# A change to a kernel

A Trainium2 kernel in Tile. Each change is traced through the code before it is run; then its result is given, and at the end why.

## The inputs

From the reference program:

~~~python
D_MODEL = 1024
BATCH = 1
SEQ = 1024
DEPTH = 1
SSD_EXPAND = 2
D_INNER = SSD_EXPAND * D_MODEL
SSD_HEAD_DIM = 64
SSD_HEADS = D_INNER // SSD_HEAD_DIM
SSD_GROUPS = 4
SSD_HEADS_PER_GROUP = SSD_HEADS // SSD_GROUPS
SSD_STATE = 128
SSD_CONV = 4
SSD_CHUNK = 128
SSD_CONV_DIM = D_INNER + 2 * SSD_GROUPS * SSD_STATE
MLA_HEADS = 16
MLA_Q_LORA = 256
MLA_KV_LORA = 128
MLA_NOPE = 64
MLA_ROPE = 32
MLA_QK_DIM = MLA_NOPE + MLA_ROPE
MLA_V_DIM = 64
MLA_WIDTH = MLA_HEADS * MLA_V_DIM
ROPE_THETA = 10000.0
ATTN_Q_BLOCK = 128
D_FF = 2816
FFN_CONV = 3
NORM_EPS = 1e-6
OFF_Z = D_INNER
OFF_XBC = OFF_Z + SSD_CONV_DIM
OFF_DT = OFF_XBC + SSD_HEADS
OFF_QA = OFF_DT + MLA_Q_LORA
OFF_KVA = OFF_QA + MLA_KV_LORA
OFF_KR = OFF_KVA + MLA_ROPE
IN_COLS = OFF_KR + 2 * D_MODEL
kernel_name = "hybrid_ssd_mla_gated_convffn"
~~~

The reference program's inputs, by name, type and shape:

~~~text
x: float32 [1, 1024, 1024]
norm_mix_g: float32 [1, 1024]
w_in: float32 [1, 1024, 7616]
conv_ssd_w: float32 [1, 4, 3072]
conv_ssd_b: float32 [1, 3072]
dt_bias: float32 [1, 32]
a_log: float32 [1, 32]
d_skip: float32 [1, 32]
ssd_norm_g: float32 [1, 2048]
w_ssd_proj: float32 [1, 2048, 1024]
q_a_norm_g: float32 [1, 256]
w_uq: float32 [1, 256, 1536]
kv_a_norm_g: float32 [1, 128]
w_ukv: float32 [1, 128, 2048]
q_norm_g: float32 [1, 96]
k_norm_g: float32 [1, 96]
w_mla_proj: float32 [1, 1024, 1024]
gate_b: float32 [1, 2048]
w_o: float32 [1, 1024, 1024]
norm_ffn_g: float32 [1, 1024]
w_up: float32 [1, 1024, 5632]
conv_ffn_w: float32 [1, 3, 5632]
conv_ffn_b: float32 [1, 5632]
w_down: float32 [1, 2816, 1024]
~~~

## The kernel

This version passes the check below. Parts that the changes do not touch are left out, as marked.

~~~python
from contextlib import ExitStack
import numpy as np
import concourse.bass as bass
import concourse.tile as tile
from concourse import mybir
from concourse._compat import with_exitstack
F32 = mybir.dt.float32
F32R = mybir.dt.float32r
I32 = mybir.dt.int32
AF = mybir.ActivationFunctionType
ALU = mybir.AluOpType
AX = mybir.AxisListType
PSUM = bass.MemoryType.PSUM
P = 128
T = 1024
NT = T // P
D = 1024
KD = D // P
# ... lines 19 to 21 left out
GROUPS = 4
MH = 16
FFT = 22
# ... lines 25 to 28 left out
CG_GATEB = CG_CONVB + 24
CG_SSDG = CG_GATEB + 16
CG_DSKIP = CG_SSDG + 16
# ... lines 32 to 42 left out
NCOL = CG_KR + 32
# ... lines 44 to 47 left out
PACE = (
# ... lines 49 to 60 left out
def tile_hybrid_layer(ctx: ExitStack, tc: tile.TileContext, x, cols, cons, w_main, w_small, w_uq, w_ukv,
                      w_ssd, w_mla, w_o, w_up, w_down, out, pace=PACE):
    nc = tc.nc
    V, S, G, PE = nc.vector, nc.scalar, nc.gpsimd, nc.tensor
    const = ctx.enter_context(tc.tile_pool(name="const", bufs=1))
    dram = ctx.enter_context(tc.tile_pool(name="dram", bufs=1, space=bass.MemoryType.DRAM))
    wpool = ctx.enter_context(tc.tile_pool(name="wpool", bufs=2))
    lt = ctx.enter_context(tc.tile_pool(name="lt", bufs=3))
    hp = ctx.enter_context(tc.tile_pool(name="hp", bufs=16))
    pl = ctx.enter_context(tc.tile_pool(name="pl", bufs=2, space=PSUM))
# ... lines 71 to 78 stand in the diff
    x2_d = dram.tile([T, D], F32, name="x2_d")
    cl = const.tile([P, NCOL], F32, name="cl")
    cn = const.tile([P, NCON], F32, name="cn")
    ident = cn[:, CC_ID:CC_ID + 128]
    tri = cn[:, CC_TRI:CC_TRI + 128]
    ones = cn[:, CC_ONE:CC_ONE + 128]
    hgb = const.tile([P, 16], F32, name="hgb")
    hds = const.tile([P, 16], F32, name="hds")
    qg = const.tile([P, 1], F32, name="qg")
# ... lines 88 to 91 left out
    def col(c):
        return cl[:, c:c + 1]
    def hs_(half):
        return slice(half * 512, half * 512 + 512)
    def rsqrt_mean(dst, ss, n):
# ... lines 97 to 100 left out
        V.tensor_scalar(dst.bitcast(I32), v.bitcast(I32), 1, None, op0=ALU.logical_shift_right)
        V.tensor_scalar(dst.bitcast(I32), dst.bitcast(I32), -1.0, float(0x5F3759DF), op0=ALU.mult, op1=ALU.add)
        for _ in range(3):
# ... lines 104 to 114 left out
    def raw_load(src, k, s, raw):
        nc.sync.dma_start(out=raw, in_=src[k * P:(k + 1) * P, s])
        return raw
    def ordered_split(raw):
        t = act_tile()
        a, v = last(mybir.EngineType.Activation), last(mybir.EngineType.DVE)
        S.copy(t[:, 0, :], raw)
        behind(a)
        V.tensor_sub(t[:, 1, :], raw, t[:, 0, :].bitcast(F32))
        behind(v)
        return t
    def split(raw, hi, lo, eng=None):
        S.copy(hi, raw)
        (eng or V).tensor_sub(lo, raw, hi.bitcast(F32))
    w_eng = [G]
    def load_split(src, n, hi, lo):
        raw = wpool.tile([P, 512], F32, name="wraw", bufs=2)[:, 0:n]
        nc.sync.dma_start(out=raw, in_=src)
        split(raw, hi, lo, w_eng[0])
    def load_w(src, shape):
        hi = wpool.tile(shape, F32R, name="whi")
        lo = wpool.tile(shape, F32R, name="wlo")
        n = shape[1] // 2
        for j in range(2):
            s = slice(j * n, (j + 1) * n)
            flat = "p a b -> p (a b)"
            load_split(src[:, s, :].rearrange(flat), 512, hi[:, s, :].rearrange(flat), lo[:, s, :].rearrange(flat))
        return hi, lo
    def mm3(ps, a, b, first, last, **more):
        (ah, al), (bh, bl) = a, b
        PE.matmul(ps, lhsT=ah, rhs=bh, start=first, stop=False, **more)
# ... lines 146 to 173 stand in the diff
    def act_tile():
        return hp.tile([P, 2, 512], F32R, name="h")
    def load_act(src, r0, s):
        raw = lt.tile([P, 512], F32, name="lt")
        nc.sync.dma_start(out=raw, in_=src[r0:r0 + P, s])
        t = act_tile()
        split(raw, t[:, 0, :], t[:, 1, :])
        return t
    def steps(ws, acts, ps, ks, n):
        for k in ks:
            hi, lo = ws[k // KD]
            mm3(ps, (hi[:, k % KD, :], lo[:, k % KD, :]), (acts[k][:, 0, :], acts[k][:, 1, :]), k == 0, k == n - 1)
            yield True
    def lin_tile():
        return pl.tile([P, 512], F32, name="lin")
    def drain(gens):
        for g in gens:
            for _ in g:
# ... lines 192 to 194 left out
    def advance(n):
        while n > 0 and background:
            r = next(background[0], None)
            if r is None:
                background.pop(0)
            elif not r:
# ... lines 201 to 207 left out
    def flush(left=0):
        while len(background) > left:
            for _ in background[0]:
                assert _
            background.pop(0)
    def norm(tiles, outs, pool, ss=None, junk=None, group=1, alternate=None):
        for i0 in range(0, 4, group):
            st = pool.tile([P, 4, group], F32, name="nst")
            for i in range(group):
                if ss is not None:
                    V.tensor_reduce(st[:, 0, i:i + 1], ss[:, i0 + i, :], axis=AX.X, op=ALU.add)
                elif i % 2:
# ... lines 220 to 223 left out
                yield
            v, r, a = st[:, 1, :], st[:, 2, :], st[:, 3, :]
            V.tensor_scalar(v, st[:, 0, :], 1.0 / D, EPS, op0=ALU.mult, op1=ALU.add)
            V.tensor_scalar(r.bitcast(I32), v.bitcast(I32), 1, None, op0=ALU.logical_shift_right)
            V.tensor_scalar(r.bitcast(I32), r.bitcast(I32), -1.0, float(0x5F3759DF), op0=ALU.mult, op1=ALU.add)
            yield
            for _ in range(3):
# ... lines 231 to 233 left out
                yield
# ... lines 235 to 261 left out
    def gate_tile(ct):
        w = gate0[0] if ct == 0 else load_w(w_main[40 + ct], [P, KD, P])
        for half in range(2):
# ... lines 265 to 268 left out
            gt = lt.tile([P, 512], F32, name="lt")
# ... lines 270 to 276 left out
    staged = []
# ... lines 278 to 281 left out
    def z_tiles(*cts):
        ws = [load_w(w_main[ct], [P, KD, P]) for ct in cts]
        i = 0
        for half in range(2):
# ... lines 286 to 298 left out
                zt = lt.tile([P, 512], F32, name="lt")
# ... lines 300 to 307 left out
    bp = bctx.enter_context(tc.tile_pool(name="bp", bufs=1))
    bps = bctx.enter_context(tc.tile_pool(name="bps", bufs=2, space=PSUM))
    with tc.tile_pool(name="ap", bufs=2) as apool, tc.tile_pool(name="bls", bufs=4, space=PSUM) as bls:
# ... lines 311 to 314 left out
        ws = [(bp.tile([P, 2, 448], F32R, name="shi", bufs=4), bp.tile([P, 2, 448], F32R, name="slo", bufs=4))
# ... lines 316 to 318 left out
        nc.sync.dma_start(out=cl[:, 0:CG_CONVW], in_=cols[:, 0:CG_CONVW])
        nc.sync.dma_start(out=cn, in_=cons[:, 0:NCON])
        raws = []
        def small_load(k):
            raws.append(apool.tile([P, 448], F32, name="wsraw", bufs=3) if k % 5 > 1 else
                        wpool.tile([P, 512], F32, name="wraw", bufs=2)[:, 0:448])
            nc.sync.dma_start(out=raws[k], in_=w_small[:, k, :])
# ... lines 326 to 329 left out
        nc.sync.dma_start(out=cl[:, CG_CONVW:NCOL], in_=cols[:, CG_CONVW:NCOL])
        def small_split(k):
            hi, lo = ws[k // 2]
            S.copy(hi[:, k % 2, :], raws[k])
            G.tensor_sub(lo[:, k % 2, :], raws[k], hi[:, k % 2, :].bitcast(F32))
            if k + 5 < KD:
                small_load(k + 5)
        ss = bp.tile([P, 2, NT], F32, name="lss")
        def small(half, k, banks):
            hi, lo = ws[k // 2]
            for i in range(4):
                tk = slice(i * P, (i + 1) * P)
                mm3(banks[i][:, :448], (h[half][k][:, 0, tk], h[half][k][:, 1, tk]), (hi[:, k % 2, :], lo[:, k % 2, :]),
                    k == 0, k == KD - 1)
        for _ in range(WARM):
            PE.transpose(bps.tile([P, 512], F32, name="tps")[:, 0:P], ident, ident)
        n0, n1 = [norm(xs[i:i + 4], xs[i:i + 4], apool, junk=sq, group=4) for i in (0, 4)]
        for _ in range(4):
# ... lines 348 to 350 left out
        for half in range(2):
            tiles = xs[4 * half:4 * half + 4]
            banks = [bls.tile([P, 512], F32, name="bl") for _ in range(4)]
            for k in range(KD):
                if half:
                    fill()
                h[half].append(transposed(tiles, k, CG_MIX, bps))
                if not half:
                    for _ in range(1 if 1 < k < 6 else 2):
                        next(n1)
                    if k + 1 < KD:
                        small_split(k + 1)
                    else:
                        gate0.append(load_w(w_main[40], [P, KD, P]))
# ... lines 365 to 370 left out
            small(half, KD - 1, banks)
            if not half:
                drain([n1])
                fill()
            for i in range(4):
                t = 4 * half + i
                S.copy(sm[:, t, :], banks[i][:, :448])
                junk = bp.tile([P, 384], F32, name="ljunk", bufs=1)
                S.activation(junk[:, 0:256], sm[:, t, 32:288], AF.Square, accum_out=ss[:, 0, t:t + 1])
                S.activation(junk[:, 256:384], sm[:, t, 288:416], AF.Square, accum_out=ss[:, 1, t:t + 1])
            if not half:
# ... lines 382 to 389 stand in the diff
    rsqrt_mean(rr[:, 1, :], ss[:, 1, :], 128)
    for half in range(2):
        ts_ = slice(4 * half, 4 * half + 4)
        V.tensor_tensor(sm[:, ts_, 32:288], sm[:, ts_, 32:288],
                        rr[:, 0, ts_].unsqueeze(2).broadcast_to([P, 4, 256]), op=ALU.mult)
        V.tensor_tensor(sm[:, ts_, 288:416], sm[:, ts_, 288:416],
                        rr[:, 1, ts_].unsqueeze(2).broadcast_to([P, 4, 128]), op=ALU.mult)
    for half in range(2):
        for b in range(3):
# ... lines 399 to 402 left out
            s = hs_(half)
# ... lines 404 to 406 left out
            V.scalar_tensor_tensor(dl, ps, g, dh.bitcast(F32), op0=ALU.mult, op1=ALU.subtract)
# ... lines 408 to 413 left out
    for tab, c0 in ((rq, CG_QR), (rk, CG_KR)):
        g1 = cl[:, c0:c0 + 16].unsqueeze(1).broadcast_to([P, NT, 16])
        g2 = cl[:, c0 + 16:c0 + 32].unsqueeze(1).broadcast_to([P, NT, 16])
        G.tensor_tensor(tab[:, 0], cos, g1, op=ALU.mult)
        G.tensor_tensor(tab[:, 1], sin, g2, op=ALU.mult)
        G.tensor_tensor(tab[:, 2], sin, g1, op=ALU.mult)
        G.tensor_tensor(tab[:, 3], cos, g2, op=ALU.mult)
    kr = sm[:, :, 416:448]
    sq = bq.tile([P, NT, 32], F32, name="krsq")
    V.tensor_tensor(sq, kr, kr, op=ALU.mult)
    V.tensor_reduce(krs, sq, axis=AX.X, op=ALU.add)
    tmp = bq.tile([P, NT, 16], F32, name="krtmp")
    G.tensor_tensor(krr[:, :, 0:16], kr[:, :, 0:16], rk[:, 0], op=ALU.mult)
    G.tensor_tensor(tmp, kr[:, :, 16:32], rk[:, 1], op=ALU.mult)
    G.tensor_tensor(krr[:, :, 0:16], krr[:, :, 0:16], tmp, op=ALU.subtract)
    G.tensor_tensor(krr[:, :, 16:32], kr[:, :, 0:16], rk[:, 2], op=ALU.mult)
    G.tensor_tensor(tmp, kr[:, :, 16:32], rk[:, 3], op=ALU.mult)
    G.tensor_tensor(krr[:, :, 16:32], krr[:, :, 16:32], tmp, op=ALU.add)
# ... lines 432 to 434 left out
    V.tensor_tensor(v, sm[:, :, 0:32], cl[:, CG_DTB:CG_DTB + 32].unsqueeze(1).broadcast_to([P, NT, 32]),
                    op=ALU.add)
    V.tensor_scalar(e, v, -1.0, None, op0=ALU.mult)
    V.tensor_tensor(e, e, v, op=ALU.min)
    S.activation(e, e, AF.Exp)
    V.tensor_scalar(u, e, 2.0, None, op0=ALU.add)
    V.reciprocal(u, u)
    V.tensor_tensor(e, e, u, op=ALU.mult)
    V.tensor_tensor(u, e, e, op=ALU.mult)
# ... lines 444 to 446 left out
    V.scalar_tensor_tensor(dtt, dtt, 1.0, e, op0=ALU.add, op1=ALU.mult)
    V.tensor_scalar(v, v, 0.0, None, op0=ALU.max)
    V.scalar_tensor_tensor(dtt, dtt, 2.0, v, op0=ALU.mult, op1=ALU.add)
    ea = bq.tile([P, HEADS], F32, name="ea")
    S.activation(ea, cl[:, CG_ALOG:CG_ALOG + 32], AF.Exp)
# ... lines 452 to 464 left out
    V.tensor_scalar(dtt, dtt, 0.5, None, op0=ALU.mult)
# ... lines 466 to 468 left out
    for half in range(2):
# ... lines 470 to 476 left out
    with tc.tile_pool(name="cp", bufs=2) as cp, tc.tile_pool(name="pss", bufs=4, space=PSUM) as pss, \
            tc.tile_pool(name="psv", bufs=2, space=PSUM) as psv:
# ... lines 479 to 489 left out
        def qkv_steps(pr):
            lo = cp.tile([P, 640], F32R, name="wql", bufs=1)
# ... lines 492 to 559 left out
        def maxima(pr, half, hd):
# ... lines 561 to 576 left out
            mc = mcol[hd][:, 0:P:32]
# ... lines 578 to 587 left out
        def key_block(pr, half, j, hd, accs):
# ... lines 589 to 599 left out
            if j == 0:
                accs.append(cp.tile([P, 512], F32, name="acc"))
# ... lines 602 to 610 left out
        def output(pr, half, accs, pv):
# ... lines 612 to 620 left out
            r0 = 4 * (2 * pr + half)
# ... lines 622 to 637 left out
        def attention():
# ... lines 639 to 652 left out
            units = 0
# ... lines 654 to 691 left out
    with tc.tile_pool(name="dp", bufs=2) as dp, tc.tile_pool(name="psx", bufs=1, space=PSUM) as psx, \
            tc.tile_pool(name="psy", bufs=1, space=PSUM) as psy:
# ... lines 694 to 697 left out
        for raw in craws:
# ... lines 699 to 776 left out
        def ssd_state(g, c, inp, st):
            hs = slice(8 * g, 8 * g + 8)
            _, _, _, xde, bt = inp
# ... lines 780 to 789 left out
        def ssd_output(g, c, inp, st):
            abc, seg, xdt, _, _ = inp
# ... lines 792 to 804 left out
            if (g, c) != (GROUPS - 2, NT - 1):
# ... lines 806 to 809 left out
            V.scalar_tensor_tensor(x[:, :, cs], zts.pop(0), 0.5, x[:, :, cs], op0=ALU.mult, op1=ALU.mult)
        sums = {}
        squared = [None]
        def ssd_squares(g, c):
            if c % 4 == 0:
                sums[g, c // 4] = dp.tile([P, 512], F32, name="sqs")
            sq = dp.tile([P, 4, P], F32, name="sq_", bufs=1)
            S.activation(sq, chan[g][:, :, c * P:(c + 1) * P], AF.Square)
            G.tensor_tensor(sq[:, 0:2, :], sq[:, 0:2, :], sq[:, 2:4, :], op=ALU.add)
            G.tensor_tensor(sums[g, c // 4][:, (c % 4) * P:(c % 4 + 1) * P], sq[:, 0, :], sq[:, 1, :], op=ALU.add)
            squared[0] = behind(None)
        def ssd_steps(g):
            st = None
            nxt = ssd_inputs(g, 0)
            yield
            for c in range(NT):
                inp = nxt
                nst = None
                if c < NT - 1:
# ... lines 829 to 831 left out
                    yield
                    nxt = ssd_inputs(g, c + 1)
                    yield
# ... lines 835 to 838 left out
                yield
        def ssd_finish(g, half):
            x, s = chan[g], hs_(half)
            if half:
                ssd_squares(g, NT - 1)
                yield
            np_ = psy.tile([P, 512], F32, name="np_")
            for i in range(4):
                PE.matmul(np_[:, i:i + 1], lhsT=sums[g, half][:, i * P:(i + 1) * P], rhs=ones[:, 0:1],
                          start=True, stop=True)
            rr = dp.tile([P, 4], F32, name="grr")
            rsqrt_mean(rr, np_[:, 0:4], 512)
            yield
            yield
            np_ = psy.tile([P, 512], F32, name="np_")
            for i in range(4):
                PE.transpose(np_[:, i * P:(i + 1) * P], rr[:, i:i + 1].broadcast_to([P, P]), ident)
            for j in range(4):
# ... lines 857 to 884 stand in the diff
        def normalize(n):
            if stores:
                nc.sync.dma_start(out=stores[0][0], in_=stores[0][1])
                stores.pop()
            if loaded:
                raw, rb, dst = loaded.pop()
                G.tensor_tensor(raw, raw, rb, op=ALU.mult)
                behind(squared[0])
                stores.append((dst, raw))
            if n < 16:
                k, s = n // 2, hs_(n % 2)
# ... lines 896 to 898 left out
                for hd in range(2):
                    r0 = 4 * (2 * k + n % 2) + 2 * hd
                    nc.sync.dma_start(out=rb[64 * hd:64 * hd + 64, :],
                                      in_=l_d[r0:r0 + 2, :].rearrange("a b -> (a b)").partition_broadcast(64))
                loaded.append((raw, rb, at_d[k * P:(k + 1) * P, s]))
        def mla_tiles():
            at1 = []
            count = [0]
            def at1_step(j):
                if j % 4 == 2 and 6 <= j < 38:
                    at1.append(ordered_split(staged.pop(0)))
                if j % 4 == 0 and j < 32:
                    staged.append(raw_load(at_d, j // 4, hs_(1), lt.tile([P, 512], F32, name="lt")))
            def y_step(j):
                if 8 <= j < 16 and j % 2 == 0:
                    ya0[j // 2 - 4] = ordered_split(staged.pop(0))
                if 25 <= j:
                    ya0[j - 21] = ordered_split(staged.pop(0))
                if j < 24 and j % 2 == 0:
                    k = j // 2
# ... lines 919 to 925 stand in the diff
                gt = dp.tile([P, 512], F32, name="rb", bufs=3) if n % 5 < 3 else \
                    dp.tile([P, T], F32, name="chan", bufs=4)[:, 0:512]
                ps = lin_tile()
                for k, _ in enumerate(steps([w], (at, at1)[half], ps, range(KD), KD)):
                    if k == 2:
                        nc.gpsimd.dma_start(out=gt, in_=g_d[(8 + ct) * P:(9 + ct) * P, s])
                    if side:
                        side(count[0])
                    count[0] += 1
                    yield True
                V.scalar_tensor_tensor(gt, gt, 1.0, ps, op0=ALU.add, op1=ALU.mult)
                nc.sync.dma_start(out=m_d[ct * P:(ct + 1) * P, s], in_=gt)
            for ct in range(4):
                w = load_w(w_mla[ct], [P, KD, P])
# ... lines 940 to 942 left out
                    behind(name)
                yield from one(w, ct, 0, at1_step)
            for ct in range(4, 8):
                w = load_w(w_mla[ct], [P, KD, P])
                for half in range(2):
                    yield from one(w, ct, half, at1_step)
            count[0] = 0
            for ct in range(4):
# ... lines 951 to 957 stand in the diff
                for kk in range(KD):
                    while ya0[quarter_k(kk, 0)] is None:
                        yield False
                    quarter_step(ps, ws[i], ya0[quarter_k(kk, 0)], kk, True)
                    yield True
        abc_load(0)
        ls = dp.tile([P, P], F32, name="bt")
        lv = l_d.rearrange("r (c t) -> (r c) t", t=P)
        for n, _ in enumerate(conv_group(0)):
# ... lines 967 to 975 left out
        background.append(z_tiles(11))
        fins = []
        for g in range(GROUPS):
            if g + 1 < GROUPS:
# ... lines 980 to 984 left out
            for u, _ in enumerate(ssd_steps(g)):
                advance((u + 1) * n // 23 - u * n // 23)
                if (u % 2 or u == 0) and fins and next(fins[0], 0) == 0:
                    fins.pop(0)
                if u % 3 == 1 and (g < 2 or g == 2 and u < 5):
                    normalize(8 * g + u // 3)
                if u == 14:
                    fins.append(ssd_finish(g, 0))
            fins.append(ssd_finish(g, 1))
            if g + 1 < GROUPS:
                flush(1 if g < 2 else 0)
                later()
                if g == GROUPS - 2:
                    z_load((g + 1) * NT)
        w_eng[0] = V
        background.append(first_products())
        while fins:
            advance(4)
            if next(fins[0], 0) == 0:
                fins.pop(0)
# ... lines 1005 to 1008 left out
    up = upctx.enter_context(tc.tile_pool(name="up", bufs=1))
    tpctx = ExitStack()
    flat = "p a b -> p (a b)"
# ... lines 1012 to 1014 left out
    def w_raw(q, name=None):
        q.r1 = up.tile([P, KD, P], F32, name="ur1", bufs=2)
        q.r2 = up.tile([P, KD, P], F32, name="ur2", bufs=2)
        for raw, j in ((q.r1, q.j), (q.r2, FFT + q.j)):
# ... lines 1019 to 1021 left out
    def w_tiles(n, wide=True):
        if n < 2:
            return wpool.tile([P, KD, P], F32R, name="whi"), wpool.tile([P, KD, P], F32R, name="wlo")
        k = KD if wide else 4
        return (ux[0].tile([P, k, P], F32R, name=f"xhi{n}", bufs=1), ux[0].tile([P, k, P], F32R, name=f"xlo{n}", bufs=1))
    def w_split(raw, hl, eng):
        hi, lo = [t[:, 0:raw.shape[1], :].rearrange(flat) for t in hl]
        r = raw.rearrange(flat)
        S.copy(hi, r)
        eng.tensor_sub(lo, r, hi.bitcast(F32))
        return hl
    def w_first(q):
        q.a = w_split(q.r1, w_tiles(0), G)
    def w_sums(q, t=None, eng=G):
        q.s = t or up.tile([P, KD, P], F32, name="us", bufs=1)
        eng.tensor_tensor(q.s[:, 0:4, :], q.r2[:, 0:4, :], q.r2[:, 4:8, :], op=ALU.add)
        eng.tensor_tensor(q.s[:, 4:8, :], q.s[:, 0:4, :], q.r1[:, 0:4, :], op=ALU.subtract)
        if eng is G:
            w_sums_last(q, eng)
    def w_sums_last(q, eng):
        eng.tensor_tensor(q.r2[:, 0:4, :], q.r1[:, 0:4, :], q.r2[:, 0:4, :], op=ALU.subtract)
        eng.tensor_tensor(q.r1[:, 4:8, :], q.r1[:, 4:8, :], q.s[:, 4:8, :], op=ALU.subtract)
    def w_second(q, eng=None):
        q.b = w_split(q.s, w_tiles(1), eng or G)
# ... lines 1046 to 1052 left out
    with tc.tile_pool(name="ep", bufs=2) as ep:
        x2b = []
        with tc.tile_pool(name="em", bufs=2) as em:
# ... lines 1056 to 1068 left out
            def quarter(name, i, v, t, eng):
                hi, lo = [t[:, n, :].rearrange("p (i c) -> p i c", c=P) for n in range(2)]
                S.copy(hi, v)
                eng.tensor_sub(lo, v, hi.bitcast(F32))
                BQ[name][i] = t
            pairs = [Pair() for _ in range(3)]
# ... lines 1075 to 1077 left out
            def hp_tiles():
                return [act_tile().rearrange("p a (b c) -> p (a b) c", c=P) for _ in range(2)]
            def gates(ct, half):
                gt = em.tile([P, 512], F32, name="gt")
                nc.sync.dma_start(out=gt, in_=g_d[ct * P:(ct + 1) * P, hs_(half)])
                mt = em.tile([P, 512], F32, name="mt")
                nc.sync.dma_start(out=mt, in_=m_d[ct * P:(ct + 1) * P, hs_(half)])
                return gt, mt
            def merged(t, hl):
                hi, lo = hl[:, 0, :], hl[:, 1, :]
# ... lines 1088 to 1183 stand in the diff
                nc.sync.dma_start(out=bigs[half], in_=x[hs_(half), :].rearrange("(i p) c -> p i c", p=P))
            ms = ma + ml
            for half in range(2):
                s = hs_(half)
                if half:
                    m12 = [merged(mr[i], em.tile([P, 2, 512], F32R, name="mu", bufs=4)) for i in range(4)]
                    ms = m12 + m22
                    x0 = [x2b[0][:, i, :] for i in range(4)]
                    drain([norm(x0, x0, ep, x2ss[0], group=4)])
                big = bigs[half]
                x2b.append(big)
                sq4 = ep.tile([P, 4, 2], F32, name="sq4")
                x2ss.append(sq4)
                slot = 0
                nq = 0
                for ch in range(2):
                    banks = [bank6() for _ in range(4)]
# ... lines 1201 to 1208 stand in the diff
                            raw = wpool.tile([P, 512], F32, name="wraw", bufs=2)
                            nc.sync.dma_start(out=raw.rearrange("p (b c) -> p b c", c=256),
                                              in_=w_o[2 * ch:2 * ch + 2, n // 4, :, n % 4, :].rearrange("b p c -> p b c"))
                            split(raw, wh[:, k, :], wl[:, k, :], w_eng[0])
                        if not half and ch and n_ > 1:
                            if n_ == 2:
                                m22 = []
# ... lines 1216 to 1222 stand in the diff
                            w_sums(q, act_tile().rearrange("p a (b c) -> p (a b) c", c=P).bitcast(F32) if n_ else None)
                        if half and (ch, n_) == (1, 3):
                            q2.a = hp_tiles()
                            for n in range(2):
                                c = slice(n * 512, n * 512 + 512)
                                load_split(w_up[2][:, 4 * n:4 * n + 4, :].rearrange(flat), 512,
                                           q2.a[0].rearrange(flat)[:, c], q2.a[1].rearrange(flat)[:, c])
                        for i in range(4):
                            tk = slice(i * P, (i + 1) * P)
                            for k in range(2):
                                m = ms[2 * kp + k]
                                mm3(banks[i], (m[:, 0, tk], m[:, 1, tk]), (wh[:, k, :], wl[:, k, :]),
                                    n_ == 0 and k == 0, n_ == 3 and k == 1)
                            if n_ == 3:
                                V.tensor_tensor(big[:, i, qs], banks[i], big[:, i, qs], op=ALU.add)
                                junk = em.tile([P, 512], F32, name="mt")
                                S.activation(junk, big[:, i, qs], AF.Square, accum_out=sq4[:, i, ch:ch + 1])
# ... lines 1240 to 1243 left out
                            if half and i % 2 and slot > 5 and nq < KD:
                                quarter("11" if nq < 4 else "21", nq % 4, h2_raw(nq, 0), act_tile(), G)
# ... lines 1246 to 1249 left out
        f_d = dram.tile([FFT // 2, P, 7, 512], F32, name="f_d")
        even = []
        def product(ps, hl, c0, name, first, last):
            hi, lo = hl
            for i in range(4):
                b = BQ[name][i]
                mm3(ps, (hi[:, c0 + i, :], lo[:, c0 + i, :]), (b[:, 0, :], b[:, 1, :]), first and i == 0, last and i == 3,
                    skip_group_check=True)
                yield True
        def p12(q, x=None):
            q.x = x or lin_tile()
            q.y = bank6()
            yield from product(q.x, q.a, 0, "11", True, True)
            yield from product(q.y, q.a, 4, "21", True, True)
        def gate_row(q):
            q.ug = up.tile([P, T + 2], F32, name="ug", bufs=2)
            G.memset(q.ug[:, 0:2], 0.0)
        def c11(q):
            s1 = lt.tile([P, 512], F32, name="lt")
            S.copy(s1, q.x)
            V.tensor_tensor(q.ug[:, 2:514], q.y, s1, op=ALU.add)
        def p5(q, z=None):
            q.z = bank6()
            drain([product(q.z, q.b, 0, "t1", True, True)])
            q.q = lt.tile([P, 512], F32, name="lt") if z is None else z
            S.copy(q.q, q.z)
        def p6(q):
            drain([product(q.x, q.b, 4, "t2", False, True)])
            q.s2 = lt.tile([P, 512], F32, name="lt")
            S.copy(q.s2, q.x)
        def p7(q):
            drain([product(q.x, q.c, 0, "t3", False, True)])
        def value_row(q):
            q.uv = ux[0].tile([P, T + 2], F32, name="uv", bufs=2)
            G.memset(q.uv[:, 0:2], 0.0)
# ... lines 1285 to 1287 left out
        def conv_begin(q, kind, u, half):
            c = bank6()
            ct = kind * FFT + q.j
# ... lines 1291 to 1325 left out
        def totals(q, eng=G):
            kp = q.j // 2
# ... lines 1328 to 1333 left out
            def raw():
                if q.j == FFT - 1:
                    return lt.tile([P, 512], F32, name="lt")
# ... lines 1337 to 1360 left out
        def low(left=0):
            while len(late) > left:
                lo, v, hi, name, i, t = late.pop(0)
                V.tensor_sub(lo, v, hi.bitcast(F32))
                BQ[name][i] = t
        def job(name, i, v, t, minuend=None, subtrahend=None):
            if minuend is not None:
                V.tensor_tensor(v, minuend, subtrahend, op=ALU.subtract)
            hi, lo = [t[:, n, :].rearrange("p (i c) -> p i c", c=P) for n in range(2)]
# ... lines 1370 to 1404 left out
        st = up.tile([P, KD, P], F32R, name="us", bufs=1)
# ... lines 1406 to 1415 left out
        V.tensor_tensor(q0.q, q0.x, q0.q, op=ALU.add)
# ... lines 1417 to 1420 left out
        V.tensor_tensor(q1.q, q1.x, q1.q, op=ALU.add)
# ... lines 1422 to 1438 left out
    s1 = lt.tile([P, 512], F32, name="lt")
# ... lines 1440 to 1453 left out
    for half, c in enumerate(begun):
# ... lines 1455 to 1516 left out
        before, q = q, nx
    def first_high(k):
# ... lines 1519 to 1523 left out
        for raw, tile in ((a, act_tile), (b, tq)):
            hi, lo = [tile().rearrange(rows) for _ in range(2)]
# ... lines 1526 to 1528 left out
        for hi, lo, raw in first[k]:
# ... lines 1530 to 1544 left out
    t = lt.tile([P, 512], F32, name="lt")
# ... lines 1546 to 1553 left out
    for half in (1, 0):
# ... lines 1555 to 1561 left out
    with tc.tile_pool(name="fp", bufs=1) as fp:
# ... lines 1563 to 1572 left out
        def stored(half, ch, t, i=slice(0, 4)):
            o = out[hs_(half), ch * 512:ch * 512 + 512].rearrange("(i p) c -> p i c", p=P)
            nc.sync.dma_start(out=o[:, i, :], in_=t[:, i, :])
        def acts(k, n):
            a = raw_a()
            nc.sync.dma_start(out=a, in_=f_d[k][:, n:n + 2, :])
            return split_pair(a.rearrange(rows), act_tile)
# ... lines 1580 to 1591 left out
        def split_two(pieces):
            hi, lo = [tq().rearrange(rows) for _ in range(2)]
# ... lines 1594 to 1632 left out
        for i, (n, k) in enumerate(blocks):
# ... lines 1634 to 1648 left out
            a0, a1, b0, b1 = ready[n, k]
# ... lines 1650 to 1652 left out
            waiting.append((a1, b1, n < 2 and k == 0, n != 1 and k == nk - 1))
# ... lines 1654 to 1658 left out
            while waiting:
                products(yb, *waiting.pop(0), range(2, 4) if n == 0 and k == 2 else range(4))
# ... lines 1661 to 1725 left out
        np.eye(P, dtype=f),
# ... lines 1727 to 1745 left out
def kernel(**inputs):
# ... lines 1747 to 1750 left out
    for name, v in _layout(inputs).items():
        arrays[f"in_{name}"] = v
        args.append(nc.dram_tensor(f"in_{name}", v.shape, F32, kind="ExternalInput").ap())
# ... lines 1754 to 1758 left out
~~~

## The check

Each version is built for the chip and then run in the instruction-level simulator with its race detector on. The run must end, and the outputs must be finite and agree with the reference within bounds. A version can fail by a data race, a semaphore race, a deadlock, NaN or inf, wrong values, a read of memory that it has not written, or a refusal by the build. The simulator fills memory that was never written with NaN and refuses most reads of bytes that still belong to an earlier tile. Tile gives a tile its slot at its first write; tiles of one tag take their slots in the order in which the code first writes them, while other ready work may be reordered; a deadlock over slots is found when the kernel is built.

## Change 1, to the kernel above

~~~diff
--- before.py
+++ after.py
@@ -71,8 +71,7 @@
     ac_d = dram.tile([NT, HEADS, P], F32, name="ac_d")
     at_d = dram.tile([D, T], F32, name="at_d")
     l_d = dram.tile([4 * MH, 256], F32, name="l_d")
-    y_d = dram.tile([2 * D, 512], F32, name="y_d")
-    t_d = {n: dram.tile([D, 512], F32, name=f"t_d{n}") for n in ("s1", "s2", "s3", "s4", "22")}
+    y_d = dram.tile([2 * D, T], F32, name="y_d")
     z_d = dram.tile([2 * D, T], F32, name="z_d")
     g_d = dram.tile([2 * D, T], F32, name="g_d")
     m_d = dram.tile([D, T], F32, name="m_d")
@@ -146,28 +145,21 @@
         PE.matmul(ps, lhsT=ah, rhs=bl, start=False, stop=False, **more)
         PE.matmul(ps, lhsT=al, rhs=bh, start=False, stop=last, **more)
     def quarter_k(kk, h):
-        return 8 * (kk // 4) + 4 * (kk // 2 % 2) + 2 * h + kk % 2
+        return 8 * (kk // 4) + 4 * h + kk % 4
     def quarter_w(ct, h, kp):
-        return w_ssd[ct, kp].rearrange("p (g h j) c -> h p g (j c)", h=2, j=2)[h]
+        return w_ssd[ct, kp][:, 4 * h:4 * h + 4, :].rearrange("p a b -> p (a b)")
     def quarter_raw(ct, h):
         raws = [wpool.tile([P, 512], F32, name="wraw", bufs=2) for _ in range(2)]
         for kp, raw in enumerate(raws):
-            nc.sync.dma_start(out=raw.rearrange("p (g c) -> p g c", c=256), in_=quarter_w(ct, h, kp))
+            nc.sync.dma_start(out=raw, in_=quarter_w(ct, h, kp))
         return raws
-    def quarter_split(raws, minus=False):
+    def quarter_split(raws):
         f = "p a b -> p (a b)"
         hi, lo = [wpool.tile([P, KD, P], F32R, name=w).rearrange(f) for w in ("whi", "wlo")]
         n = 1024 // len(raws)
         for k, raw in enumerate(raws):
-            h, l = hi[:, n * k:n * k + n], lo[:, n * k:n * k + n]
-            if minus:
-                S.mul(h, raw, -1.0)
-                V.scalar_tensor_tensor(l, raw, -1.0, h.bitcast(F32), op0=ALU.mult, op1=ALU.subtract)
-            else:
-                split(raw, h, l)
+            split(raw, hi[:, n * k:n * k + n], lo[:, n * k:n * k + n])
         return [v.rearrange("p (a b) -> p a b", b=P) for v in (hi, lo)]
-    def load_q(ct, h):
-        return quarter_split(quarter_raw(ct, h))
     def quarter_step(ps, w, t, kk, first):
         mm3(ps, (w[0][:, kk, :], w[1][:, kk, :]), (t[:, 0, :], t[:, 1, :]), first and kk == 0, kk == KD - 1,
             skip_group_check=True)
@@ -382,8 +374,6 @@
                 G.tensor_scalar(hgb, cl[:, CG_GATEB:CG_GATEB + 16], 0.5, None, op0=ALU.mult)
                 G.tensor_scalar(hds, cl[:, CG_DSKIP:CG_DSKIP + 16], 0.5, None, op0=ALU.mult)
                 G.tensor_scalar(qg, col(CG_QG), QSCALE, None, op0=ALU.mult)
-                minus = cl[:, CG_SSDG:CG_SSDG + 16].rearrange("p (g j) -> p g j", j=4)[:, :, 2:4]
-                G.tensor_scalar(minus, minus, -1.0, None, op0=ALU.mult)
                 start_end = len(nc.cur_bb.bb.instructions)
     rr = bp.tile([P, 2, NT], F32, name="lrr")
     rsqrt_mean(rr[:, 0, :], ss[:, 0, :], 256)
@@ -857,28 +847,12 @@
                 V.scalar_tensor_tensor(x[:, j, s], x[:, j, s], col(CG_SSDG + 4 * g + j), np_,
                                        op0=ALU.mult, op1=ALU.mult)
                 r0 = (4 * g + j) * P
-                if half == 0 and g == GROUPS - 1:
+                if g == GROUPS - 1 and half == 0:
                     t = act_tile()
                     split(x[:, j, s], t[:, 0, :], t[:, 1, :])
                     ya0[4 * g + j] = t
-                elif half == 0:
-                    nc.sync.dma_start(out=y_d[r0:r0 + P, :], in_=x[:, j, s])
-            def form(v, *names, **more):
-                for n in names:
-                    (nc.gpsimd if more else nc.sync).dma_start(
-                        out=t_d[n][2 * g * P:2 * (g + 1) * P, :].rearrange("(j p) t -> p j t", p=P), in_=v, **more)
-            a1, a2 = x[:, 0:2, s], x[:, 2:4, s]
-            if half == 0:
-                form(a1, "s2", "s3", "s4")
-                yield
-                yield
-                form(a2, "s4", accum_op=ALU.add)
-            else:
-                form(a1, "s1")
-                form(a2, "22")
-                form(a1, "s3", "s2", "s4", accum_op=ALU.add)
-                yield
-                form(a2, "s1", "s2", "s4", accum_op=ALU.add)
+                nc.sync.dma_start(out=y_d[r0:r0 + P, s], in_=x[:, j, s])
+            if half:
                 finished[0] = g + 1
             yield
         loaded, stores = [], []
@@ -919,7 +893,7 @@
                     raw = dp.tile([P, 512], F32, name="nb") if 4 <= k < 6 else \
                         dp.tile([P, 8, P], F32, name="abc", bufs=3).rearrange("p a b -> p (a b)")[:, 0:512] if k > 8 else \
                         lt.tile([P, 512], F32, name="lt")
-                    staged.append(raw_load(y_d, k, slice(0, 512), raw))
+                    staged.append(raw_load(y_d, k, hs_(0), raw))
             def one(w, ct, half, side=None):
                 s = hs_(half)
                 n = turn[0] = turn[0] + 1
@@ -951,7 +925,7 @@
                 yield from one(load_w(w_mla[ct], [P, KD, P]), ct, 1, y_step)
             ya0[11] = ordered_split(staged.pop(0))
         def first_products():
-            ws = [load_q(i, 0) for i in range(2)]
+            ws = [quarter_split(quarter_raw(i, 0)) for i in range(2)]
             for i in range(2):
                 ps = lin_tile()
                 head.append(ps)
@@ -1088,96 +1062,114 @@
                 S.mul(hi, t, 0.5)
                 V.scalar_tensor_tensor(lo, t, 0.5, hi.bitcast(F32), op0=ALU.mult, op1=ALU.subtract)
                 return hl
-            def gated(gm, c, t, minus=False):
+            def gated(gm, c, t):
                 gt, mt = gm
                 V.scalar_tensor_tensor(gt, gt, 1.0, c, op0=ALU.add, op1=ALU.mult)
-                if minus:
-                    V.tensor_tensor(t, mt, gt, op=ALU.subtract)
-                else:
-                    V.tensor_tensor(t, gt, mt, op=ALU.add)
-            def raw_q(t, ct, h, **more):
+                V.tensor_tensor(t, gt, mt, op=ALU.add)
+                return t
+            def raw_q(t, ct, h):
                 for kp in range(2):
-                    (nc.gpsimd if more else nc.sync).dma_start(
-                        out=t[:, 4 * kp:4 * kp + 4, :].rearrange("p (g j) c -> p g (j c)", j=2),
-                        in_=quarter_w(ct, h, kp), **more)
+                    nc.sync.dma_start(out=t[:, 512 * kp:512 * kp + 512], in_=quarter_w(ct, h, kp))
             merge = len(nc.cur_bb.bb.instructions)
             e1, e2 = [ep.tile([P, 4, D], F32, name="x2") for _ in range(2)]
-            e1 = e1.rearrange("p i (k c) -> p i k c", c=P)
-            ur = [up.tile([P, KD, P], F32, name=f"ur{n}", bufs=2) for n in (1, 1, 2, 2)]
+            sums = e2.rearrange("p i (k c) -> p (i k) c", c=512)
             us = [em.tile([P, 2, 512], F32, name="mu", bufs=4) for _ in range(4)]
             mr = [em.tile([P, 512], F32, name="mr", bufs=4) for _ in range(4)]
+            mc = [t[:, n * 512:n * 512 + 512] for t in [up.tile([P, T + 2], F32, name="ug", bufs=2) for _ in range(2)]
+                  for n in range(2)]
             X = head + [bank6() for _ in range(2)]
             Z = [None] * 4
             ma, ml = [], []
-            units = [(p, i) for p in (1, 2, 3, 7, 6, 5, 4) for i in range(4)]
-            source = {3: "s4", 7: "s3", 6: "s2", 5: "s1", 4: "22"}
-            following = {2: 3, 3: 7, 7: 6, 6: 5, 5: 4}
-            ws, raws, gm, forms, fresh = {}, {}, {}, {n: [] for n in source}, []
+            units = [(p, i) for p in (1, 2, 7, 6, 5, 3, 4) for i in range(4)]
+            sources = [(p, kk) for p in (7, 6, 5, 3, 4) for kk in range(KD)]
+            ws, raws, fresh, gm, forms = {}, {}, {}, {}, {n: [] for n in (7, 6, 5, 3, 4)}
             forms[1], forms[2] = [[ya0[quarter_k(kk, h)] for kk in range(KD)] for h in range(2)]
-            plus = dict(accum_op=ALU.add)
+            plain = {1: (0, 0), 2: (0, 1), 3: (4, 1)}
+            other = {7: (4, 0), 6: (0, 0), 5: (4, 1), 4: (0, 1)}
             def weights_raw(n):
                 if n < len(units):
                     p, i = units[n]
-                    if p < 4:
-                        raws[p, i] = quarter_raw(i + 4 if p == 3 else i, 0 if p == 1 else 1)
+                    if p in plain:
+                        raws[n] = quarter_raw(plain[p][0] + i, plain[p][1])
+                    else:
+                        raws[n] = up.tile([P, KD, P], F32, name=f"ur{1 + n % 2}", bufs=2).rearrange(flat)
+                        raw_q(raws[n], other[p][0] + i, other[p][1])
             def weights(n):
                 if n < len(units):
                     p, i = units[n]
-                    r = raws[p, i] if p < 4 else [(ur[i] if p == 5 else e1[:, i]).rearrange(flat)]
-                    ws[p, i] = quarter_split(r, p in (2, 6))
+                    r, e = raws[n], e1[:, i]
                     if p == 7:
-                        raw_q(e1[:, i], i, 0, **plus)
+                        V.tensor_tensor(e, e, r, op=ALU.subtract)
                     elif p == 6:
-                        raw_q(e1[:, i], i, 1, **plus)
+                        V.tensor_tensor(e, e, r, op=ALU.add)
+                    elif p in (5, 4):
+                        V.tensor_tensor(r, r, e, op=ALU.subtract)
+                    ws[n] = quarter_split(r if p in plain else [r if p < 6 else e])
+            def acts_raw(m):
+                if m < len(sources):
+                    p, kk = sources[m]
+                    h, half = {7: (0, 1), 6: (1, 1), 5: (0, 0), 3: (1, 0), 4: (1, 1)}[p]
+                    fresh[m] = raw_load(y_d, quarter_k(kk, h), hs_(half), lt.tile([P, 512], F32, name="lt"))
+                    if p == 7:
+                        raw_load(y_d, quarter_k(kk, 0), hs_(0), sums[:, kk])
+            def acts(m):
+                p, kk = sources[m]
+                r, t = sums[:, kk], fresh[m]
+                if p == 7:
+                    V.tensor_tensor(r, r, t, op=ALU.subtract)
+                elif p == 6:
+                    V.tensor_tensor(r, t, r, op=ALU.subtract)
+                elif p == 5:
+                    V.tensor_tensor(t, r, t, op=ALU.add)
+                elif p == 3:
+                    V.tensor_tensor(t, t, r, op=ALU.subtract)
+                forms[p].append(ordered_split(r if p > 5 else t))
             def finish_unit(p, i):
-                c, d, f = us[i][:, 0, :], us[i][:, 1, :], e2[:, i, 0:512]
+                c, d, f = us[i][:, 0, :], us[i][:, 1, :], mc[i]
                 if p == 1:
                     S.copy(c, X[i])
                 elif p == 2:
                     V.tensor_tensor(c, Z[i], c, op=ALU.add)
-                elif p == 3:
-                    S.copy(f, Z[i])
-                    gated(gm[i], c, c)
-                    ma.append(merged(c, em.tile([P, 2, 512], F32R, name="ma", bufs=4)))
                 elif p == 6:
                     S.copy(d, X[i])
                 elif p == 5:
-                    S.copy(c, X[i])
-                    V.tensor_tensor(f, X[i], f, op=ALU.add)
-                    V.tensor_tensor(c, Z[i], c, op=ALU.add)
+                    S.copy(f, X[i])
+                    V.tensor_tensor(f, Z[i], f, op=ALU.add)
+                elif p == 3:
+                    ma.append(merged(gated(gm[i], c, c), em.tile([P, 2, 512], F32R, name="ma", bufs=4)))
                 elif p == 4:
-                    gated(gm[i], f, f, True)
-                    ml.append(merged(f, act_tile()))
                     V.tensor_tensor(d, Z[i], d, op=ALU.add)
+            def second_quadrant(i, gm):
+                ml.append(merged(gated(gm, X[i], mr[i]), act_tile()))
             for i in range(2):
                 finish_unit(1, i)
             weights_raw(2)
             weights(2)
             weights_raw(3)
+            for i in range(4):
+                raw_q(e1[:, i], 4 + i, 1)
             for n in range(2, len(units)):
                 p, i = units[n]
                 weights(n + 1)
                 weights_raw(n + 2)
-                while fresh:
-                    forms[following[units[n - 1][0]]].append(ordered_split(fresh.pop(0)))
-                if p in following:
-                    v = t_d[source[following[p]]]
-                    for k in ((0, 1, 2), (3, 4, 5), (6, 7), ())[i]:
-                        fresh.append(raw_load(v, k, slice(0, 512), lt.tile([P, 512], F32, name="lt")))
-                if p == 2:
-                    raw_q(e1[:, i], i + 4, 1)
-                    raw_q(e1[:, i], i + 4, 0, **plus)
-                elif p == 7:
-                    raw_q(ur[i], i + 4, 0)
-                    raw_q(ur[i], i, 0, **plus)
-                if p in (3, 4):
-                    gm[i] = gates(i if p == 3 else 4 + i, 0)
-                if p in (2, 3, 7):
+                for m in range(2 * n - 8, 2 * n - 6):
+                    if 0 <= m < len(sources):
+                        acts(m)
+                for m in range(2 * n - 6, 2 * n - 4):
+                    if m >= 0:
+                        acts_raw(m)
+                if p == 3:
+                    gm[i] = gates(i, 0)
+                elif p == 4 and i < 2:
+                    gm[4 + i] = gates(4 + i, 0)
+                if p in (2, 7):
                     Z[i] = bank6()
-                b = X[i] if p in (1, 6, 5) else Z[i]
+                b = X[i] if p in (1, 6, 5, 3) else Z[i]
                 for kk in range(KD):
-                    quarter_step(b, ws[p, i], forms[p][kk], kk, p in (1, 2, 3, 7))
+                    quarter_step(b, ws[n], forms[p][kk], kk, p in (1, 2, 7))
                 finish_unit(p, i)
+                if p == 4 and i < 2:
+                    second_quadrant(i, gm[4 + i])
             merge_end = len(nc.cur_bb.bb.instructions)
             bigs = [ep.tile([P, 4, D], F32, name="x2") for _ in range(2)]
             for half in range(2):
@@ -1201,8 +1193,15 @@
                     qs = slice(ch * 512, (ch + 1) * 512)
                     for n_, kp in enumerate((2, 3, 0, 1) if half else range(4)):
                         if not half:
-                            c = us[n_][:, ch, :]
-                            gated(gates(n_ if ch else n_ + 4, 1), c, mr[n_] if ch else c, ch == 1)
+                            if ch == 0 and n_ < 2:
+                                second_quadrant(2 + n_, gates(6 + n_, 0))
+                                ms = ma + ml
+                            else:
+                                i = 4 * ch + n_ - 2
+                                if i < 4:
+                                    gated(gates(4 + i, 1), mc[i], mc[i])
+                            if ch:
+                                gated(gates(n_, 1), us[n_][:, 1, :], mr[n_])
                         wh, wl = [wpool.tile([P, 2, 512], F32R, name=n) for n in ("whi", "wlo")]
                         for k in range(2):
                             n = 2 * kp + k
@@ -1216,7 +1215,7 @@
                                 w_raw(q0)
                                 w_raw(q1)
                             for i in range(2 * n_ - 4, 2 * n_ - 2):
-                                m22.append(merged(us[i][:, 0, :], em.tile([P, 2, 512], F32R, name="ma", bufs=4)))
+                                m22.append(merged(mc[i], em.tile([P, 2, 512], F32R, name="ma", bufs=4)))
                         if half and ch and n_ in (0, 2):
                             q = pairs[n_ // 2]
                             q.a = w_split(q.r1, hp_tiles(), V)
~~~

### Trace

1. The hunks, in the diff's order.
- `y_d` becomes `[2 * D, T]`; `t_d` goes.
- `quarter_k`, `quarter_w`, `quarter_raw`, `quarter_split`: new K partition; the minus option and `load_q` go.
- The negation of `CG_SSDG` goes.
- `ssd_finish`: plain stores to `y_d` for both halves; no accumulating DMAs, fewer yields.
- `y_step` reads `hs_(0)`; `first_products` calls `quarter_split(quarter_raw(i, 0))`.
- Merge section: other products, sums made on DVE, new `mc` in tag `ug`, raws in `ur1`/`ur2`, `e2` as `sums`, `second_quadrant`.
- Half loop: last two second quadrants, gating of `mc`, `m22` from `mc`.

2. Do weights and activations agree on K? `quarter_w` takes blocks `4*h:4*h+4` of each kp, giving [P,512]. `quarter_k` = `8*(kk//4)+4*h+kk%4`: h=0 gives 0-3, 8-11; h=1 gives 4-7, 12-15. kk=5, h=1 is 13: kp 1, block 5, which is position 1 of that slice. They agree. `w_ssd[ct, kp]` holds 8 blocks of 128, since the old view split it as (g h j) with h=j=2 and rows of 256.

3. Who writes `y_d` before each read? `r0=(4*g+j)*P` with slice `s` runs for every g and both halves, the last group's half 0 included. `y_step` reads k 0..11 of half 0. The merge reads k 12-15 of half 0 (product 3) and of half 1 (6, 4). `while fins` empties all finishers first, and Tile records the DRAM write-to-read dependence. The Trainium skill's DMA page says only the completion semaphore orders such a pair, and Tile generates those waits. Each element has one writer now, so the removed accumulates leave no ordering need.

4. Is a sign left behind? The negated `CG_SSDG` columns, the `minus` of `quarter_split`, and the DMA sums that used them all go together. `ssd_finish` now multiplies by the plain gain. Nothing printed still expects a negation.

5. The algebra. Name weights A11 (ct 0-3, h0), A12, A21 (ct 4-7, h0), A22; acts B11 (h0, half 0), B12, B21, B22.
- Products 1 and 2: X=A11B11, c=X; Z=A12B21, c=C11.
- 7: e=A22-A21, r=B11-B12, Z=e·r.
- 6: e=A22-A21+A11, r=B22-B11+B12; X adds it; d=X.
- 5: weight A22-e=A21-A11, act r+B11=B22+B12. X becomes A22B22-A22B11+A22B12+A21B11; f=X+Z=A22B22+A21B12=C22.
- 3: A22(B21-r) adds A22B21-A22B22+A22B11-A22B12, so X=A21B11+A22B21=C21.
- 4: (A12-e)B22 is added to Z; d = A11B12+A12B22=C12.
All four quadrants are right.

6. Do they land with their gates? c uses `gates(i,0)`; X uses `gates(4+i,0)` in `second_quadrant`; `mc[i]` uses `gates(4+i,1)`; `us[n_][:,1,:]` uses `gates(n_,1)` into `mr[n_]`. `m12` merges `mr`, `m22` merges `mc`. Index i=4*ch+n_-2 takes 0,1 at ch 0 n_ 2,3 and 2,3 at ch 1 n_ 0,1; `m22` needs 0,1 at n_=2 and 2,3 at n_=3. `ms` reaches eight entries at ch 0, n_=1, and entries 4 and up are read from n_=2. Closed.

7. Pipeline trips. n=3 loads m=0,1; n=4 splits m=0,1 and loads 2,3; n=7 splits 6,7, so `forms[7]` has eight at n=8. n=15 splits m=22,23 before product 5 at n=16. n=23 splits 38,39 before product 4 at n=24. Weights: `weights(n+1)` follows `weights_raw` issued one unit earlier.

8. Can `hp` (16 slots) deadlock? `ya0` fills 16. The h0 eight are last read by unit 3, and m=0..7 are split at n=4..7; the h1 eight end at unit 7 and m=8..15 start at n=8. The pattern repeats every four units, to m=32..39 at n=20..23 over product 5's slots. `ml` tiles at n=24, 25 take product 3's slots. It fits.

9. `lt` has 3 slots: two live, consumed before the next two loads. `wraw`: both slots are taken per plain unit after the previous split. `ur1`, `ur2`: alternate by n, at most two raws outstanding. `whi`/`wlo`: units n and n+1. `x2`: `e1` first written by `raw_q` before the loop, `e2` at n=3, released by n=26 and n=19; `bigs` follow. `gt`/`mt`: each pair is consumed in its own unit. `mu` and `ma` are reused after their last reads: `m22` takes `ma` slots at ch 1 n_=2, after kp 0 ran.

10. PSUM banks. X[2], X[3] and four Z make six. The Z of product 7 takes slots of product 2's, read at `finish_unit(2, i)`. X[2], X[3] now live past the merge: `banks` needs four for kp=0, and all four Z are free after product 4. X[3] is read at n_=1 without needing a new bank, and ch 1 then finds two free and the rest after the adds. No cycle. The definition of `bank6` is left out; the old order kept X[2], X[3] across eight later Z tiles, so it is not a strict rotation.

11. Start flags: `first` holds for products 1, 2, 7; 6, 5, 3 add on X and 4 on Z. The Trainium skill's PSUM page says a matmul without `first_mm` adds where bits are set, and engine reads leave bits alone. Each bank holds a single group's region, so nothing clears it in between. Engine reads between accumulations get Tile's waits.

12. Operands. `S.copy(f, X[i])` then `V.tensor_tensor(f, Z[i], f)`: one PSUM input. `gated(gm, X[i], mr[i])`: one PSUM input. `sums` is contiguous [P,8,512]; `e1[:, i]` is [P,1024] like its raw. In-place updates of r and e follow the earlier splits on tracked tiles.

13. Does `mc` in tag `ug` collide with `gate_row`? Its two tiles are last read at half 0, ch 1, n_=2 and n_=3; the calls of `gate_row` are left out. The tag, its shape and bufs=2 match, so no space grows. The name `sums` is rebound, but the SSD generators that used the dictionary have ended.

14. Forecast: the printed lines show a consistent recombination with slots in order. The riskiest new access is X[3] staying in its bank into the output loop, closed by four free Z banks and the read at n_=1. Some risk stays in the hidden callers. A pass is expected.

Verdict before the run: it passes the check (chance of passing: 84 in 100).

### Result

The version passed the check. It also gave the right result on a Trainium2 chip.

## Why change 1 passed

A near version produced NaN or inf:

~~~text
NonfiniteError: y_d_75 has 65536 nan elements, 100%
~~~

From that version to this one:

~~~diff
--- before.py
+++ after.py
@@ -852,6 +852,5 @@
                     split(x[:, j, s], t[:, 0, :], t[:, 1, :])
                     ya0[4 * g + j] = t
-                else:
-                    nc.sync.dma_start(out=y_d[r0:r0 + P, s], in_=x[:, j, s])
+                nc.sync.dma_start(out=y_d[r0:r0 + P, s], in_=x[:, j, s])
             if half:
                 finished[0] = g + 1
@@ -1199,5 +1198,5 @@
                                 ms = ma + ml
                             else:
-                                i = 2 * ch + n_ - 2
+                                i = 4 * ch + n_ - 2
                                 if i < 4:
                                     gated(gates(4 + i, 1), mc[i], mc[i])
~~~

The easiest place to break is the store of the last SSD group's first half. `ya0[4 * g + j] = t` already holds those tiles in SBUF for product 2, so a DRAM copy looks redundant. Product 3 still needs them raw: `raw_load(y_d, quarter_k(kk, h), hs_(half), ...)` with `h, half = (1, 0)` reads k = 4 to 7 and 12 to 15, and rows 12 to 15 belong to group 3. The unconditional `nc.sync.dma_start(out=y_d[r0:r0 + P, s], in_=x[:, j, s])` writes them.

The near version put that store under `else:`, so the half 0 columns of those four row blocks stayed unwritten. Its message counts 65536 elements, 128 × 512, the size of one `raw_load`. The likely read is k = 12 (product 3, kk = 4, m = 28, issued at n = 17). The check's statement that unwritten memory is NaN decides the case.

The near version's other line, `i = 2 * ch + n_ - 2`, gives 0, 1 at ch 0 and 0 to 3 at ch 1. It would gate `mc[0]` and `mc[1]` twice, and `mc[2]` and `mc[3]` only at `n_` 2 and 3. That effect alone was not run. Here `4 * ch + n_ - 2` visits 0, 1, 2, 3 once each.

The rest holds by code: the seven products recombine to the four quadrants.

The trace in hindsight. The forecast was right. Step 3 decided it: it listed the product 3 read of k 12-15 in half 0 and found its writer, "the last group's half 0 included". Step 6 closed the other line in which the near version differs, with the indices 0 to 3. Step 10 is false where it says "the old order kept X[2], X[3] across eight later Z tiles": the old `if p in (2, 3, 7)` took twelve, and eight is the new count. Steps 10 and 13 rested on left-out lines, `bank6` and the calls of `gate_row`. The result settles that neither gives a slot deadlock in this version. Step 14 ranked the X[3] bank as the riskiest access; the near run failed on `y_d`.

To carry over. When a change replaces precomputed DRAM sums by raw reloads, list every row block and column half that each product reloads and find its store, including blocks that also stay in SBUF for another product.
